# A change to a kernel

A Trainium2 kernel in raw Bass. Each change is traced through the code before it is run; then its result is given, and at the end why.

## The inputs

From the reference program:

~~~python
D_MODEL = 1024
BATCH = 1
SEQ = 512
DEPTH = 1
CHUNK = 64
Q_BLOCK = 128
N_MEM = 256
EPS = 1e-6
SB_HD = 128
SB_HEADS = D_MODEL // SB_HD
SB_W = SB_HEADS * SB_HD
ML_HEADS = 4
ML_HD = D_MODEL // ML_HEADS
ML_W = ML_HEADS * ML_HD
X_HEADS = 4
X_HD = D_MODEL // X_HEADS
X_W = X_HEADS * X_HD
CONV_W = 4
D_FF = 4 * D_MODEL
N_BRANCH = 3
IN_SIZES = (SB_W, SB_W, SB_W, ML_W, ML_W, ML_W, ML_W, ML_HEADS, ML_HEADS, X_W, N_BRANCH * D_MODEL)
IN_SPLITS = tuple(int(v) for v in np.cumsum(IN_SIZES)[:-1])
N_IN = int(sum(IN_SIZES))
GRID_W = 64
CTX_LEN = 256
N_BRANCH_2 = 4
MIX_WIDTH = D_MODEL // N_BRANCH_2
POOL_WINDOWS = (2, 4, 8, 16)
POOL_GROUPS = len(POOL_WINDOWS)
FNET_GROUPS = 4
HYENA_ORDER = 2
HYENA_BANDS = 16
HYENA_POS_DIM = 1 + 2 * HYENA_BANDS
HYENA_FILTER_HIDDEN = 64
HYENA_DECAY_TARGET = 1e-2
HYENA_FAST_DECAY = 0.3
HYENA_SLOW_DECAY = 1.5
HYENA_DECAY_SHIFT = 0.05
SHORT_CONV = 3
NA_HEAD_DIM = 64
NA_HEADS = MIX_WIDTH // NA_HEAD_DIM
NA_WIN_H = 8
def setup_inputs(seed=0):
    out = dict(first_inputs(seed))
    for name, value in second_inputs(seed + 1).items():
        if name != "x":
            out[name + "_2"] = value
    return out
def setup_inputs(seed=0):
    import zlib
    import numpy as np
    out = dict(_drawn_inputs(seed))
    spreads = {}
    factors = {'g_mix': 4.226,
     'b_gate': 8.0,
     'conv_b': 64.0,
     'ml_norm_g': 8.0,
     'g_mem': 8.0,
     'q_norm_g': 8.0,
     'k_norm_g': 8.0,
     'g_mlp': 3.335,
     'ctx_2': 6.533,
     'c_ctx_2': 3.08,
     'b_mod_2': 8.0,
     'norm1_g_2': 8.0,
     'norm2_g_2': 40.668,
     'pool_scale_2': 59.437,
     'hyena_conv_b_2': 29.659,
     'hyena_filt_w1_2': 6.187,
     'hyena_filt_b1_2': 8.0,
     'hyena_filt_w2_2': 5.972,
     'hyena_filt_b2_2': 8.0,
     'hyena_filt_w3_2': 5.218,
     'hyena_filt_b3_2': 39.774,
     'hyena_freq_2': 8.0,
     'na_rpb_2': 200.0,
     'ffn_conv_b_2': 200.0,
     'final_norm_g_2': 25.722}
    for name, (base, spread) in spreads.items():
        noise = np.random.default_rng([zlib.crc32(name.encode()), seed]).standard_normal(out[name].shape)
        drawn = base * np.exp(spread * noise) if base else spread * noise
        out[name] = jnp.asarray(drawn.astype(out[name].dtype))
    for name, factor in factors.items():
        out[name] = (out[name] * factor).astype(out[name].dtype)
    return out
~~~

## The kernel

This version passes the check below. Parts that the changes do not touch are left out, as marked.

~~~python
from contextlib import ExitStack
import numpy as np
import concourse.bass as bass
from concourse import mybir
F32 = mybir.dt.float32
F32R = mybir.dt.float32r
ALU = mybir.AluOpType
ACT = mybir.ActivationFunctionType
AX = mybir.AxisListType.X
P = 128
D = 1024
KT = D // P
S = 512
TT = S // P
M = 256
MT = M // P
EPS = 1e-6
SB_HEADS, SB_HD = 8, 128
ML_HEADS, ML_HD = 4, 256
X_HEADS, X_HD = 4, 256
FF_TILES = 4 * D // P
MIX = 256
GATES2 = 4
NA_HEADS, NA_HD = 4, 64
GRID = 64
# ... lines 26 to 30 left out
SLOTS = 4
# ... lines 32 to 37 left out
COL_AT, NCOLS = {}, 0
# ... lines 39 to 47 left out
class Counter:
    def __init__(self, sem, step=1):
        self.sem, self.step, self.n = sem, step, 0
# ... lines 51 to 72 left out
        self.prog, self.n, self.chunks = prog, n, chunks
        self.bodies, self.per, self.base, self.marks, self.heads = {}, {}, {}, {}, {}
class Engine:
    def __init__(self, prog, sem):
        self.prog, self.steps, self.counter = prog, [], Counter(sem)
    def do(self, emit, *waits, counter=None):
# ... lines 79 to 81 left out
        for w in waits:
# ... lines 83 to 86 left out
        if loop:
            waits = [w for w in waits if isinstance(w, Last) or w.loop is loop]
        def step(e, j):
            newest = {}
            for w in waits:
                back = 0
                if isinstance(w, Last):
                    if w.pending:
                        if w.name not in w.pending.marks:
                            continue
                        back, w = 1, w.pending.marks[w.name]
                    elif w.event is None:
                        continue
                    else:
                        w = w.event
                value, at = w.value(j, loop, back), w.reached(loop, back)
                if w.counter not in newest or at > newest[w.counter][0]:
                    newest[w.counter] = at, value
            for c, (_, value) in newest.items():
                if not isinstance(value, int) or value > 0:
                    e.wait_ge(c.sem, value)
            emit(e, j).then_inc(counter.sem, counter.step)
# ... lines 109 to 113 left out
class Program:
    def __init__(self):
        self.loop, self.marks, self.chunk = None, {}, 0
# ... lines 117 to 124 left out
    def mark(self, name, event):
        (self.loop.marks if self.loop else self.marks)[name] = event
        return event
    def last(self, name):
        if self.loop is None:
            return Last(self.marks.get(name))
        if name in self.loop.marks:
            return Last(self.loop.marks[name])
        return Last(self.marks.get(name), pending=self.loop, name=name)
    def loop_of(self, n, chunks, describe):
        if n == 0:
            return
        loop = self.loop = Loop(self, n, chunks)
        first = self.chunk
        describe()
        assert self.chunk == first + chunks and chunks % SLOTS == 0
        self.chunk = first + chunks * n
        self.loop = None
        for counter, per in loop.per.items():
            counter.n = loop.base[counter] + per * n
        self.marks.update(loop.marks)
        for engine, body in loop.bodies.items():
            def run(e, _, body=body, engine=engine):
                heads = {}
                for w in loop.heads.get(engine, []):
                    heads[w.counter] = max(heads.get(w.counter, 0), w.value(0, None))
                for c, value in heads.items():
                    if value > 0:
                        e.wait_ge(c.sem, value)
                if n == 1:
                    for s in body:
                        s(e, 0)
                else:
                    with e.Fori(0, n) as j:
                        for s in body:
                            s(e, j)
            engine.steps.append(run)
class Machine:
    def __init__(self, nc, total_chunks, stream):
        self.nc, self.prog, self.total, self.stream, self.loaded = nc, Program(), total_chunks, stream, 0
        sem = nc.alloc_semaphore
        self.pe, self.act, self.dve = (Engine(self.prog, sem(n)) for n in ("pe_done", "act_done", "dve_done"))
# ... lines 167 to 174 left out
        self.bank = [nc.alloc_psum_tensor(f"bank{b}", [P, 512], F32) for b in range(8)]
    def place(self, name, kib, shape, dtype=F32):
        return self.nc.alloc_sbuf_tensor_at(name, shape, dtype, offset=self.base + int(kib * 1024))
# ... lines 178 to 185 left out
    def take(self, matmuls, *waits, later=None):
# ... lines 187 to 193 left out
        return self.pe.do(lambda e, j: matmuls(e, j, self.whi[slot], self.wlo[slot]),
                          self.chunk_event(self.lo_split, c), *waits, counter=self.used)
# ... lines 196 to 231 left out
    def fetch(self, name, dst, src, *waits):
        self.load_chunks(self.prog.chunk + SLOTS)
        return self.sp.do(lambda e, j: e.dma_start(dst, src), *waits, counter=Counter(self.nc.alloc_semaphore(name), 16))
    def bank_free(self, b):
        return self.prog.last(f"bank{b} free")
    def free_bank(self, b, event):
        self.prog.mark(f"bank{b} free", event)
    def product_tile(self, b, hi, lo, *waits, cols=S, later=None):
        def mm(e, j, whi, wlo):
            out = self.bank[b][:, 0:cols]
            for k in range(KT):
                w = slice(k * P, (k + 1) * P)
                e.matmul(out, whi[:, w], hi[:, k, 0:cols], start=(k == 0), stop=False)
                e.matmul(out, whi[:, w], lo[:, k, 0:cols], start=False, stop=False)
                i = e.matmul(out, wlo[:, w], hi[:, k, 0:cols], start=False, stop=(k == KT - 1))
            return i
        return self.take(mm, self.bank_free(b), *waits, later=later)
    def before_group(self):
        self.split_high(self.prog.chunk + LEAD)
    def product_group(self, hi, lo, ready, cols=S):
        c, slots = self.prog.chunk, [(self.prog.chunk + i) % SLOTS for i in range(4)]
        self.prog.chunk += 4
        waits = [Event(self.lo_split, c + i + 1) for i in range(4)] + [self.bank_free(b) for b in slots]
        def mm(k, slot):
            def one(e, j):
                out, w = self.bank[slot][:, 0:cols], slice(k * P, (k + 1) * P)
                e.matmul(out, self.whi[slot][:, w], hi[:, k, 0:cols], start=(k == 0), stop=False)
                e.matmul(out, self.whi[slot][:, w], lo[:, k, 0:cols], start=False, stop=False)
                return e.matmul(out, self.wlo[slot][:, w], hi[:, k, 0:cols], start=False, stop=(k == KT - 1))
            return one
        for k in range(KT - 1):
            for slot in slots:
                self.pe.do(mm(k, slot), ready[k], *waits)
                waits = []
        used = [(slot, self.pe.do(mm(KT - 1, slot), ready[KT - 1], counter=self.used)) for slot in slots]
        for i in range(4, 4 + LEAD):
            if c + i < self.total:
                self.split_high(c + i)
        return used
    def product_rows(self, banks, hi, lo, k0, nk, width, total_k, *waits, later=None):
        def mm(e, j, whi, wlo):
            for t, b in enumerate(banks):
                tok = slice(t * P, (t + 1) * P)
                out = self.bank[b][:, 0:width]
                for n in range(nk):
                    k, w = k0 + n, slice(n * width, (n + 1) * width)
                    e.matmul(out, hi[:, k, tok], whi[:, w], start=(k == 0), stop=False)
                    e.matmul(out, lo[:, k, tok], whi[:, w], start=False, stop=False)
                    i = e.matmul(out, hi[:, k, tok], wlo[:, w], start=False, stop=(k == total_k - 1))
            return i
        if k0 == 0:
            waits = (*waits, *(self.bank_free(b) for b in banks))
        return self.take(mm, *waits, later=later)
    def split(self, hi, lo, src, *waits):
        a = self.act.do(lambda e, j: e.activation(hi(j), src(j), ACT.Copy), *waits)
        return self.dve.do(lambda e, j: e.tensor_tensor(lo(j), src(j), hi(j).bitcast(F32), ALU.subtract), a)
def program(nc, t):
# ... lines 289 to 291 left out
    prog, last, mark, place, bank = m.prog, m.prog.last, m.prog.mark, m.place, m.bank
    consts = place("consts", 48, [P, len(CONSTS), P])
    cols = place("cols", 53.5, [P, NCOLS])
    small = place("small", 55, [P, 256])
    C = {n: consts[:, i, :] for i, n in enumerate(CONSTS)}
    ident, ones = C["ident"], C["ones"]
    epsc = small[:, 255:256]
    def col(name, i=0):
        return cols[:, COL_AT[name] + i:COL_AT[name] + i + 1]
    hhi, hlo = place("hhi", 56, [P, KT, S], F32R), place("hlo", 72, [P, KT, S], F32R)
# ... lines 302 to 306 left out
    mod_row_sb, mod_row_x = place("mod_row_sb", 183.25, [P, 256]), place("mod_row_x", 203, [P, 256])
    mod = place("mod", 206.625, [P, 48, 2])
# ... lines 309 to 313 left out
    eps_set = dve.do(lambda e, j: e.memset(epsc, EPS))
    class Norm:
        def __init__(self, name, src, n, at, bufs=2, sums=7):
            self.name, self.src, self.n, self.bank, self.squared = name, src, n, sums, []
            self.sq = [place(f"{name}_sq{i}", at + i * n / 256, [P, n]) for i in range(bufs)]
            self.r = place(f"{name}_r", at + bufs * n / 256, [P, n])
        def square(self, k, *ready):
            q = self.sq[k % len(self.sq)]
            self.squared.append((k, act.do(lambda e, j: e.activation(q[:], self.src[:, k, 0:self.n], ACT.Square),
                                           *ready, last(f"{self.name} sq{k % len(self.sq)} read"))))
        def add(self):
            k, a = self.squared.pop(0)
            q = self.sq[k % len(self.sq)]
            self.sum = pe.do(lambda e, j: e.matmul(bank[self.bank][:, 0:self.n], ones, q[:], start=(k == 0), stop=(k == KT - 1)),
                             a, got_consts, m.bank_free(self.bank))
            mark(f"{self.name} sq{k % len(self.sq)} read", self.sum)
        def root(self):
            n, r = self.n, self.r
            a = act.do(lambda e, j: e.activation(r[:], bank[self.bank][:, 0:n], ACT.Sqrt, bias=epsc, scale=1.0 / D), self.sum, eps_set)
            m.free_bank(self.bank, a)
# ... lines 334 to 351 stand in the diff
    x = dve.do(lambda e, j: e.tensor_tensor(cact, csg, cin, ALU.mult), a)
    a = act.do(lambda e, j: e.activation(crhs[:, :, 0:2], cact, ACT.Copy), x)
    c_ready = dve.do(lambda e, j: e.tensor_tensor(crhs[:, :, 2:4], cact, crhs[:, :, 0:2].bitcast(F32), ALU.subtract), a)
    def mod_pair(b, row, at, *waits, later=None):
        for c in range(2):
            def mm(e, j, whi, wlo, c=c):
                for n in range(4):
                    k, w = 4 * c + n, slice(n * 256, (n + 1) * 256)
                    e.matmul(bank[b][0:4, 0:256], crhs[:, k, :], whi[:, w], start=(k == 0), stop=False, skip_group_check=True)
                    i = e.matmul(bank[b][0:2, 0:256], crhs[:, k, 0:2], wlo[:, w], start=False, stop=(k == KT - 1), skip_group_check=True)
                return i
            used = m.take(mm, c_ready, *([m.bank_free(b)] if c == 0 else []), later=later)
        made = []
        def copy():
            made.append(dve.do(lambda e, j: e.tensor_copy(row[0:4, :], bank[b][0:4, 0:256]), used, last("mod row read"), *waits))
        def turn():
            def both(e, j):
                for i in range(2):
                    ins = e.matmul(bank[b][:, 256 + 4 * i:260 + 4 * i], row[:, i * P:(i + 1) * P], ident[:, 0:4], start=True, stop=True)
                return ins
            made.append(mark("mod row read", pe.do(both, made[0], got_consts)))
        def add():
            m.free_bank(b, dve.do(lambda e, j: e.tensor_reduce(mod[:, bass.ds(at(j), 2), :], bank[b][:, 256:264].rearrange("p (t s w) -> p t w s", t=2, s=2),
                                                               AX, ALU.add), made[1]))
        return copy, turn, add
    def run_all(steps):
        for step in steps:
            step()
        steps.clear()
    def raw_tile(b, dst, *waits, on_act=None):
        w = m.product_tile(b, hhi, hlo, h_ready, later=on_act)
        store = lambda: m.free_bank(b, act.do(lambda e, j: e.activation(dst(j), bank[b][:], ACT.Copy), w, *waits))
        if on_act is None:
            store()
        else:
            on_act.append(store)
    def dve_now():
        return Event(dve.counter, dve.counter.n)
    def act_now():
        return Event(act.counter, act.counter.n)
    def pe_now():
        return Event(pe.counter, pe.counter.n)
    def used_now():
        return Event(m.used, m.used.n)
    norm = Norm("norm_mix", x0, S, 136)
# ... lines 397 to 401 left out
    h_tiles = norm.tiles(hhi, hlo, lambda k: col("g_mix", k), None)
# ... lines 403 to 411 left out
    def tiles_to(dst, scale, hi, lo, base=0, cols_=S, count=SLOTS):
# ... lines 413 to 419 left out
        for k0 in range(0, KT, nk):
            w = m.product_rows(list(range(toks)), hi, lo, k0, nk, width, KT, h_ready)
        for tt in range(toks):
            m.free_bank(tt, store(tt, bank[tt][:, 0:width], w))
    for u, (b, w) in enumerate(m.product_group(hhi, hlo, h_tiles)):
        m.free_bank(b, act.do(lambda e, j, u=u, b=b: e.activation(q[:, u, :], bank[b][:], ACT.Copy, scale=SB_HD ** -0.5), w, h_ready))
# ... lines 426 to 438 left out
    def sb_head():
        ks = dve.do(lambda e, j: e.tensor_copy(kst[:], k_[:, j, :]), sb_in, last("sb kst read"))
# ... lines 441 to 444 left out
        on_act = []
# ... lines 446 to 471 left out
        copy, turn, add = mod_pair(2, mod_row_sb, lambda j: j * 2, later=on_act)
# ... lines 473 to 484 left out
    def stored_gates(first, raw, bhi, blo, bias, sig=sig, prod=prod):
        y_ready, raw_in = dve_now(), act_now()
        def body():
            for u in range(SLOTS):
                b, half = prog.chunk % 4, u % 2
# ... lines 490 to 492 left out
                if first:
                    x = dve.do(lambda e, j, b=b, u=u, half=half: e.tensor_tensor(resid[:, j * SLOTS + u, :], bank[b][:], sig[half][:], ALU.mult), w, g)
                    m.free_bank(b, x)
                else:
                    x = dve.do(lambda e, j, b=b, half=half: e.tensor_tensor(prod[:], bank[b][:], sig[half][:], ALU.mult), w, g, last("prod read"))
                    m.free_bank(b, x)
                    mark("prod read", dve.do(lambda e, j, u=u: e.tensor_tensor(resid[:, j * SLOTS + u, :], resid[:, j * SLOTS + u, :], prod[:], ALU.add), x))
                mark(f"sig{half} read", x)
        prog.loop_of(2, SLOTS, body)
    def colj(name, i):
        return cols[:, bass.ds(i + COL_AT[name], 1)]
    stored_gates(True, resid, yhi, ylo, lambda i: colj("b_gate", i))
    sb_done = used_now()
    mqk = place("ml_qk", 104, [P, 2 * KT, S])
    mq, mk = mqk[:, 0:KT, :], mqk[:, KT:2 * KT, :]
    hm = place("ml_hm", 120, [P, ML_HEADS, TT, ML_HD])
    mv = place("ml_v", 136, [P, TT, ML_HEADS, ML_HD + 1])
    wgt = place("ml_w", 152.25, [P, 1280])
    pmat = place("ml_p", 157.25, [P, 1280])
    kst2 = place("ml_kst", 162.25, [P, 2, S])
# ... lines 513 to 519 stand in the diff
    mgate = place("ml_gate", 174.5, [P, KT, S])
    hst = place("ml_hst", 152.25, [P, TT, ML_HD])
    rows = [place(f"ml_row{i}", 156.25 + 2 * i, [P, S]) for i in range(2)]
    ml_sig = [place(f"ml_sig{i}", 162.25 + 2 * i, [P, S]) for i in range(2)], place("ml_prod", 166.25, [P, S])
    mhi, mlo = place("ml_yhi", 104, [P, KT, S], F32R), place("ml_ylo", 136, [P, KT, S], F32R)
    for i in range(2):
        zero = dve.do(lambda e, j, i=i: e.memset(pad[i][:, 0:3], 0.0), sb_done)
    onescol = dve.do(lambda e, j: e.memset(mv[:, :, :, ML_HD:ML_HD + 1], 1.0), sb_done)
    bi = prog.chunk % 4
    wi = m.product_tile(bi, hhi, hlo, h_ready)
    bf = prog.chunk % 4
    wf = m.product_tile(bf, hhi, hlo, h_ready)
    f1 = act.do(lambda e, j: e.activation(r_f[:], bank[bf][:], ACT.Identity, bias=col("b_f")), wf, sb_done)
    i1 = act.do(lambda e, j: e.activation(r_i[:], bank[bi][:], ACT.Identity, bias=col("b_i")), wi, sb_done)
# ... lines 534 to 536 left out
    a = act.do(lambda e, j: e.activation(r_t[:], r_t[:], ACT.Exp, scale=-1.0), a)
    a = act.do(lambda e, j: e.activation(r_t[:], r_t[:], ACT.Ln, bias=1.0), a)
    x = dve.do(lambda e, j: e.scalar_tensor_tensor(r_f[:], r_f[:], 0.0, r_t[:], ALU.min, ALU.subtract), a)
    x1 = dve.do(lambda e, j: e.memset(r_a[:], 1.0), sb_done)
    x = dve.do(lambda e, j: e.tensor_tensor_scan(r_t[:], r_a[:], r_f[:], 0.0, ALU.mult, ALU.add), x, x1)
    x = dve.do(lambda e, j: e.tensor_tensor(r_i[:], r_i[:], r_t[:], ALU.subtract), x)
    x = dve.do(lambda e, j: e.tensor_tensor_scan(r_f[:], r_a[:], r_i[:], 0.0, ALU.mult, ALU.max), x)
    x = dve.do(lambda e, j: e.tensor_tensor(r_t[:], r_t[:], r_f[:], ALU.add), x)
    acol = small[:, 0:16].rearrange("p (t h) -> p t h", t=TT)
    gcol = small[:, 16:32].rearrange("p (t h) -> p t h", t=TT)
    gate_rows = x
    rows_in = act_now()
    def conv_tiles(dst, first):
        for u in range(SLOTS):
            b, p = prog.chunk % 4, u % 2
            w = m.product_tile(b, hhi, hlo, h_ready)
            a = act.do(lambda e, j, b=b, p=p: e.activation(pad[p][:, 3:S + 3], bank[b][:], ACT.Copy), w, zero, last(f"pad{p} read"))
            m.free_bank(b, a)
            x = dve.do(lambda e, j, u=u, p=p: e.tensor_scalar(acc[p][:], pad[p][:, 0:S], colj("conv_w", j * SLOTS + (u + first)),
                                                              colj("conv_b", j * SLOTS + (u + first)), ALU.mult, ALU.add), a, last(f"acc{p} read"))
            for tap in range(1, 4):
# ... lines 558 to 567 stand in the diff
        conv_tiles(mqk, 0)
        for u in range(2):
            act.do(lambda e, j, u=u: e.activation(mo[:, j * 2 + u, :], mo[:, j * 2 + u, :], ACT.Sigmoid), act_now())
    prog.loop_of(4, SLOTS, with_out_gates)
    conv_done = dve_now()
    for tt in range(TT):
        ta = pe.do(lambda e, j, tt=tt: e.transpose(bank[4][:, tt * P:(tt + 1) * P], r_i[:, tt * P:(tt + 1) * P], ident), gate_rows, m.bank_free(4))
        tg = pe.do(lambda e, j, tt=tt: e.transpose(bank[5][:, tt * P:(tt + 1) * P], r_t[:, tt * P:(tt + 1) * P], ident), gate_rows, m.bank_free(5))
    ac = act.do(lambda e, j: e.activation(acol, bank[4][:].rearrange("p (t c) -> p t c", t=TT)[:, :, 0:ML_HEADS], ACT.Copy), tg)
    m.free_bank(4, ac)
    gc = act.do(lambda e, j: e.activation(gcol, bank[5][:].rearrange("p (t c) -> p t c", t=TT)[:, :, 0:ML_HEADS], ACT.Exp, scale=-1.0), tg)
    m.free_bank(5, gc)
    ml_in = act_now()
    ssq = small[:, 32:48]
    den = small[:, 48:52]
    rden = small[:, 52:56]
    def ml_head():
        sl = dve.do(lambda e, j: e.tensor_copy(selst[:], consts[:, j + CONSTS.index("sel0"), :]), last("selst read"))
        ks = dve.do(lambda e, j: e.tensor_copy(kst2[:], mk[:, bass.ds(j * 2, 2), :]), conv_done, last("ml kst read"))
        mx = pe.do(lambda e, j: e.matmul(bank[3][:], selst[:], r_f[:], start=True, stop=True), sl, ml_in, m.bank_free(3))
# ... lines 588 to 596 left out
        on_act = []
# ... lines 598 to 601 left out
        for c in range(TT):
            a = act.do(lambda e, j, c=c: e.activation(wgt[:, diag(c)], dg[:, c, :], ACT.Exp, bias=small[:, bass.ds(j + c * 4, 1)]),
                       d, ac, last("wgt read"))
            if c < TT - 1:
                a = act.do(lambda e, j, c=c: e.activation(wgt[:, CUT[c] + P:CUT[c + 1]], bank[3][:, (c + 1) * P:S], ACT.Exp,
                                                          bias=small[:, bass.ds(j + c * 4, 1)]))
# ... lines 608 to 628 left out
        copy, turn, add = mod_pair(2, mod_row, lambda j: j * 2 + 16, later=on_act)
# ... lines 630 to 641 left out
    def ml_out():
        pairs = [mod_pair(i, mod_row, lambda j, i=i: j * 4 + (24 + 2 * i)) for i in range(2)]
        for hh in range(2):
# ... lines 645 to 648 left out
            for c in range(2):
                b = 4 + 2 * hh + c
                def turn(e, j, b=b, c=c):
                    for i in range(TT):
                        ins = e.transpose(bank[b][:, i * P:(i + 1) * P], hst[:, i, c * P:(c + 1) * P], ident)
                    return ins
                tr = pe.do(turn, x, m.bank_free(b))
                tile = lambda j, hh=hh, c=c: j * 4 + (2 * hh + c)
                y = dve.do(lambda e, j, c=c, b=b, tile=tile: e.scalar_tensor_tensor(rows[c][:], bank[b][:], colj("ml_norm_g", tile(j)), mo[:, tile(j), :],
                                                                                    ALU.mult, ALU.mult), tr, v_read, last(f"row{c} read"))
                m.free_bank(b, y)
                mark(f"row{c} read", m.split(lambda j, tile=tile: mhi[:, tile(j), :], lambda j, tile=tile: mlo[:, tile(j), :], lambda j, c=c: rows[c][:], y))
            mark("hst turned", tr)
            pairs[hh][1]()
            pairs[hh][2]()
    prog.loop_of(ML_HEADS // 2, SLOTS, ml_out)
    stored_gates(False, mgate, mhi, mlo, lambda i: colj("b_gate", i + 8), *ml_sig)
    ml_done = used_now()
    mem = place("x_mem", 104, [P, KT, M])
    memhi, memlo = place("x_memhi", 112, [P, KT, M], F32R), place("x_memlo", 120, [P, KT, M], F32R)
    xk = place("x_k", 128, [P, KT, M])
# ... lines 670 to 676 stand in the diff
    xp = place("x_p", 186, [P, TT, M])
    xpt = place("x_pt", 190, [P, MT, S])
# ... lines 679 to 749 stand in the diff
        qs = dve.do(lambda e, j: e.tensor_copy(xqst[:], xq[:, bass.ds(j * 2, 2), :]), rq_set, last("xqst read"))
        vs = dve.do(lambda e, j: e.tensor_copy(xvst[:], xv[:, :, bass.ds(j * X_HD, X_HD)]), last("xvst read"))
        for tt in range(TT):
            def logits(e, j, tt=tt):
                for k in range(2):
                    i = e.matmul(bank[4 + tt][:, 0:M], xqst[:, k, tt * P:(tt + 1) * P], xk[:, j * 2 + k, :], start=(k == 0), stop=(k == 1))
                return i
            lg = pe.do(logits, qs, m.bank_free(4 + tt))
            x = dve.do(lambda e, j, tt=tt: e.tensor_reduce(mxs[:, tt:tt + 1], bank[4 + tt][:, 0:M], AX, ALU.max), lg, last("mxs read"))
        mark("xqst read", lg)
        on_act = []
        for k in range(2):
            raw_tile(k, lambda j, k=k: xgate[:, j * 2 + k, :], mem_done, on_act=on_act)
        x = dve.do(lambda e, j: e.scalar_tensor_tensor(nb, mxs, -1.0, small[:, bass.ds(j * 4 + 68, 4)], ALU.mult, ALU.mult), x, last("nb read"))
        mark("mxs read", x)
        for tt in range(TT):
            a = act.do(lambda e, j, tt=tt: e.activation(xp[:, tt, :], bank[4 + tt][:, 0:M], ACT.Exp, bias=nb[:, tt:tt + 1],
                                                        scale=small[:, bass.ds(j * 4 + (68 + tt), 1)], accum_out=rsum[:, tt:tt + 1]), x, last("xp read"))
# ... lines 768 to 771 left out
        for tt in range(TT):
            x2 = dve.do(lambda e, j, tt=tt: e.tensor_scalar(xp[:, tt, :], xp[:, tt, :], rinv[:, tt:tt + 1], None, ALU.mult), x)
        for mt in range(MT):
            def turn(e, j, mt=mt):
                for tt in range(TT):
                    i = e.transpose(bank[4 + mt][:, tt * P:(tt + 1) * P], xp[:, tt, mt * P:(mt + 1) * P], ident)
                return i
# ... lines 779 to 782 left out
        copy, turn, add = mod_pair(2, mod_row_x, lambda j: j * 2 + 40, later=on_act)
# ... lines 784 to 796 left out
    prog.loop_of(X_HEADS, SLOTS, x_head)
    stored_gates(False, xgate, xhi, xlo, lambda i: colj("b_gate", i + 16))
    x_done = used_now()
    mixhi, mixlo = place("mixhi", 104, [P, KT, S], F32R), place("mixlo", 120, [P, KT, S], F32R)
    m.before_group()
    gated = dve_now()
    mix_tiles = [m.split(lambda j, k=k: mixhi[:, k, :], lambda j, k=k: mixlo[:, k, :], lambda j, k=k: resid[:, k, :], gated, x_done) for k in range(KT)]
    mix_ready = mix_tiles[-1]
    got_x = m.fetch("in_x_again", resid[:], t["xT"], mix_ready)
    gsc = small[:, 100:148]
    x = dve_now()
    for w in range(2):
        x = dve.do(lambda e, j, w=w: e.tensor_tensor(mod[:, :, w], mod[:, :, w], cols[:, COL_AT["b_mod"]:COL_AT["b_mod"] + 48], ALU.add), x)
    SH1, SC1, G1, SH2, SC2, G2 = range(0, 48, 8)
    for at, which, gain, scale in ((0, 0, "norm1_g", SC1), (8, 1, "norm1_g", SC1), (16, 0, "norm2_g", SC2)):
        mod_ready = dve.do(lambda e, j, at=at, which=which, gain=gain, scale=scale: e.scalar_tensor_tensor(
            gsc[:, at:at + 8], mod[:, scale:scale + 8, which], 1.0, cols[:, COL_AT[gain]:COL_AT[gain] + 8], ALU.add, ALU.mult), x)
    ctx = place("ctx", 136, [P, KT, M])
    chi, clo = place("ctxhi", 144, [P, KT, M], F32R), place("ctxlo", 152, [P, KT, M], F32R)
    kctx = place("kctx", 198.25, [P, 2, M])
# ... lines 817 to 823 stand in the diff
            b, w = group[i]
        else:
            b = prog.chunk % 4
            w = m.product_tile(b, mixhi, mixlo, mix_ready)
        if i in (1, 2):
            for k in range(4 * (i - 1), 4 * i):
                ctx_norm.square(k, got_ctx)
                ctx_norm.add()
        x = dve.do(lambda e, j, i=i, b=b: e.tensor_tensor(resid[:, i, :], bank[b][:], resid[:, i, :], ALU.add), w, got_x)
        m.free_bank(b, x)
        if i:
            norm.add()
        norm.square(i, x)
# ... lines 837 to 861 stand in the diff
    ft = [place(f"ff_t{i}", 172 + 2 * i, [P, S]) for i in range(2)]
    def up_tiles(ready, free, first=0, group=None):
        for u in range(SLOTS):
            b, p = prog.chunk % 4, u % 2
            if group:
                b, w = group[u]
            else:
                w = m.product_tile(b, hhi, hlo, ready)
            a = act.do(lambda e, j, b=b, p=p: e.activation(fr[p][:], bank[b][:], ACT.Relu), w, last(f"fr{p} read"))
            m.free_bank(b, a)
            x = dve.do(lambda e, j, p=p: e.tensor_tensor(ft[p][:], fr[p][:], fr[p][:], ALU.mult), a, last(f"ft{p} read"))
            mark(f"fr{p} read", x)
            mark(f"ft{p} read", m.split(lambda j, u=u: uhi[:, j * SLOTS + (first + u), :], lambda j, u=u: ulo[:, j * SLOTS + (first + u), :], lambda j, p=p: ft[p][:], x, free))
    def down(hi, lo, nk, ready, finish, beside=()):
        for n in range(nk // 2):
            def mm(e, j, whi, wlo, n=n):
                for o in range(4):
                    for kk in range(2):
                        k, w = 2 * n + kk, slice((kk * 4 + o) * P, (kk * 4 + o + 1) * P)
                        e.matmul(bank[o][:], whi[:, w], hi[:, k, :], start=(k == 0), stop=False)
# ... lines 882 to 890 left out
    for half in range(2):
# ... lines 892 to 902 left out
    norm = Norm("norm_tokens", resid, S, 182, bufs=4)
# ... lines 904 to 930 left out
    def sine(dst, ps, bias, *waits):
        f = cols[0:64, COL_AT["freq"]:COL_AT["freq"] + 1]
        x = dve.do(lambda e, j: e.tensor_scalar(fa[:], ps, bias, f, ALU.add, ALU.mult), *waits)
# ... lines 934 to 955 left out
        for tt in range(TT):
# ... lines 957 to 979 left out
        for tt in range(TT):
# ... lines 981 to 1005 left out
    h_tiles = norm.tiles(hhi, hlo, lambda k: gsc[:, k:k + 1], lambda k: mod[:, SH1 + k, 0:1], ff_done)
# ... lines 1007 to 1060 left out
    for i in range(14):
        if i == 0:
            group = m.product_group(hhi, hlo, h_tiles)
        for steps in list(beside) if i >= 3 else ():
# ... lines 1065 to 1071 left out
        if HY <= i < NQ:
            stored = act.do(lambda e, j, b=b: e.activation(hpad[:, 1:S + 1], bank[b][:], ACT.Copy), w, pad_zero, last("hpad read"))
            short_convolution(i - HY, stored)
        else:
            stored = act.do(lambda e, j, i=i, b=b: e.activation(pj[:, i, :], bank[b][:], ACT.Copy), w)
# ... lines 1077 to 1083 left out
    for k0 in (0, 4):
        w = m.product_rows([0, 1, 2, 3], hhi, hlo, k0, 4, MIX, KT, h_ready)
    for tt in range(TT):
        m.free_bank(tt, act.do(lambda e, j, tt=tt: e.activation(nv[:, tt, :], bank[tt][:, 0:MIX], ACT.Copy), w))
# ... lines 1088 to 1095 left out
    NE = 2 * ROWS - 2
    bias = place("na_bias", 178, [P, NA_HEADS, NE * GRID])
# ... lines 1098 to 1101 left out
    for tt in range(TT):
# ... lines 1103 to 1110 left out
    def position_chunk(s, n, parts, ready, later=None):
# ... lines 1112 to 1144 left out
    def hyena_order():
        turned = []
        for i, b in enumerate((2, 0)):
            def turn(e, j, i=i, b=b):
                for tt in range(TT):
                    ins = e.transpose(bank[b][:, tt * P:(tt + 1) * P], pj[:, HY + i, tt * P:(tt + 1) * P], ident)
                return ins
# ... lines 1152 to 1159 left out
        for dst in (zc, zs):
            on_act, used = [], []
# ... lines 1162 to 1179 left out
        def times(y, a1, b1, a2, b2, op, g, *waits):
            cs = lambda j: bass.ds(j * MIX, MIX)
            x = dve.do(lambda e, j: e.tensor_tensor(y[:, g, :], a1[:, g, :], b1[:, g, cs(j)], ALU.mult), *waits)
# ... lines 1183 to 1192 left out
        ready = product(zc, kr, zs, ks_, ALU.subtract, ych, ycl, yc)
        yield
        on_act = []
# ... lines 1196 to 1199 left out
        ready = product(zc, ks_, zs, kr, ALU.add, ysh, ysl, ys)
# ... lines 1201 to 1215 left out
    for hh in range(2):
        for i in range(2):
            q_zero = dve.do(lambda e, j, hh=hh, i=i: e.memset(qz[hh][i][:], 0.0), pj_done, spec_done)
    def mixers():
# ... lines 1220 to 1242 left out
        def outputs(hh, tq, probs):
            ph, at = slice(64 * hh, 64 * hh + 64), slice(tq * P, (tq + 1) * P)
            for b, k0, nk in ((6, 0, TT), (7, TT, MT)):
                def turn(e, j, b=b, k0=k0, nk=nk):
                    for k in range(nk):
                        ins = e.transpose(bank[b][:, k * P:(k + 1) * P], pr[:, (k0 + k) * P:(k0 + k + 1) * P], ident)
                    return ins
# ... lines 1250 to 1266 left out
        steps = [(hh, tq) for hh in range(2) for tq in range(TT)]
        scored = scores(*steps[0])
        for n, (hh, tq) in enumerate(steps):
# ... lines 1270 to 1285 left out
        m.split(lambda j, i=i: yhi2[:, i, :], lambda j, i=i: ylo2[:, i, :], lambda j, src=src: pj[:, src, :], *mixed, *mixed_pe)
# ... lines 1287 to 1319 left out
    norm = Norm("norm_ffn", resid, S, 138)
# ... lines 1321 to 1331 left out
    h_tiles = norm.tiles(hhi, hlo, lambda k: gsc[:, 16 + k:17 + k], lambda k: mod[:, SH2 + k, 0:1], merged)
# ... lines 1333 to 1340 left out
    def ffn_up(first, group=None):
# ... lines 1342 to 1371 left out
    norm = Norm("norm_final", resid, S, 192, bufs=4)
    def finish(group):
        def one(o, w):
            x = gated_add(G2, 4 * group + o, o, w)
            norm.square(4 * group + o, x)
            return x
        return one
    down(fhi, flo, FFN_TILES, f_ready, finish(0))
    down(fhi, flo, FFN_TILES, f_ready, finish(1), beside=[norm.add] * 4)
# ... lines 1381 to 1385 left out
    stored = []
# ... lines 1387 to 1403 left out
def stream_plan():
    plan = []
    full = list(range(KT))
    def tiles(w, first, n, ks=full):
        for i in range(n):
            plan.append((w, ks, first + i * P, P))
    def rows(w, first, width, n, k_tiles=KT):
        nk = CHUNK // width
        for i in range(n):
            for k0 in range(0, k_tiles, nk):
                plan.append((w, list(range(k0, k0 + nk)), first + i * width, width))
    sbq, sbk, sbv, mq, mk, mv, mo = (i * D for i in range(7))
    mi = 7 * D
    xq = mi + 2 * ML_HEADS
    gate = xq + D
    tiles("w_in", sbq, 8)
    tiles("w_in", sbk, 8)
    rows("w_in", sbv, 512, 2)
    for h in range(SB_HEADS):
        tiles("w_in", gate + h * P, 1)
        tiles("w_in", mo + h * P, 1)
        rows("w_mod", h * 256, 256, 1)
    tiles("w_sb_proj", 0, 8)
    tiles("w_i", 0, 1)
    tiles("w_f", 0, 1)
    rows("w_in", mv, 512, 2)
    tiles("w_in", mq, 8)
    tiles("w_in", mk, 8)
    for h in range(ML_HEADS):
        tiles("w_in", gate + D + h * ML_HD, 2)
# ... lines 1434 to 1443 stand in the diff
    tiles("w_x_proj", 0, 8)
    tiles("w_out", 0, 8)
    k_at = MIX * 6
    tiles("w_in_2", k_at, 2)
    rows("w_in_2", k_at + MIX, MIX, 1)
    for half in range(2):
        tiles("w_ff1", half * 2 * D, 16)
        for g in range(2):
            for n in range(FF_TILES // 4):
                k = half * (FF_TILES // 2) + 2 * n
                plan.append(("w_ff2", [k, k + 1], g * 512, 512))
    tiles("w_in_2", 0, 14)
    rows("w_in_2", k_at + MIX, MIX, 1)
    for mat in ("cos0", "sin0"):
        for n in range(2):
            plan.append((mat, "pairs", 2 * n, P))
    for mat in ("fcos", "fsin"):
        rows(mat, 0, 512, 1, TT)
# ... lines 1462 to 1479 left out
def shape_constants():
    f = np.float32
    r = np.arange(P)
    before = (r[:, None] < r[None, :])
# ... lines 1484 to 1498 left out
    lo, hi = np.clip(n[None] - win[:, None] // 2, 0, S), np.clip(n[None] - win[:, None] // 2 + win[:, None], 0, S)
# ... lines 1500 to 1511 left out
def kernel(**inputs):
# ... lines 1513 to 1517 left out
    def columns(v, n):
        return v.reshape(n, P).T
# ... lines 1520 to 1545 left out
    for dst, (name, ks, first, width) in zip(stream, plan):
# ... lines 1547 to 1574 left out
~~~

## The check

Each version is built for the chip and then run in the instruction-level simulator with its race detector on. The run must end, and the outputs must be finite and agree with the reference within bounds. A version can fail by a data race, a semaphore race, a deadlock, NaN or inf, wrong values, a read of memory that it has not written, or a refusal by the build. The simulator fills memory that was never written with NaN and refuses most reads of bytes that still belong to an earlier tile.

## Change 1, to the kernel above

~~~diff
--- before.py
+++ after.py
@@ -334,18 +334,30 @@
             self.rr = dve.do(lambda e, j: e.reciprocal(r[:], r[:]), a, got_cols)
         def tile(self, k, hi, lo, gain, shift, *waits):
             q, n, src, r, g = self.sq[k % len(self.sq)], self.n, self.src, self.r, gain(k)
+            s = None if shift is None else shift(k)
             x = dve.do(lambda e, j: e.scalar_tensor_tensor(q[:], src[:, k, 0:n], g, r[:], ALU.mult, ALU.mult),
                        self.rr, last(f"{self.name} sq{k % len(self.sq)} read"))
             if shift is None:
-                x = m.split(lambda j: hi[:, k, 0:n], lambda j: lo[:, k, 0:n], lambda j: q[:], x, *waits)
+                a = act.do(lambda e, j: e.activation(hi[:, k, 0:n], q[:], ACT.Copy), x, *waits)
             else:
-                s = shift(k)
                 a = act.do(lambda e, j: e.activation(hi[:, k, 0:n], q[:], ACT.Identity, bias=s), x, *waits)
-                x = dve.do(lambda e, j: e.scalar_tensor_tensor(lo[:, k, 0:n], q[:], s, hi[:, k, 0:n].bitcast(F32), ALU.add, ALU.subtract), a)
-            mark(f"{self.name} sq{k % len(self.sq)} read", x)
-            return x
-        def tiles(self, hi, lo, gain, shift, *waits):
-            return [self.tile(k, hi, lo, gain, shift, *waits) for k in range(KT)]
+            def low():
+                if shift is None:
+                    x = dve.do(lambda e, j: e.tensor_tensor(lo[:, k, 0:n], q[:], hi[:, k, 0:n].bitcast(F32), ALU.subtract), a)
+                else:
+                    x = dve.do(lambda e, j: e.scalar_tensor_tensor(lo[:, k, 0:n], q[:], s, hi[:, k, 0:n].bitcast(F32), ALU.add, ALU.subtract), a)
+                return mark(f"{self.name} sq{k % len(self.sq)} read", x)
+            return low
+        def tiles(self, hi, lo, gain, shift, *waits, after={}, ks=range(KT)):
+            events, low = [], None
+            for k in ks:
+                following = self.tile(k, hi, lo, gain, shift, *waits)
+                if low:
+                    events.append(low())
+                low = following
+                for step in after.get(k, ()):
+                    step()
+            return events + [low()]
     cin = cols[:, COL_AT["c"]:COL_AT["c"] + 16].rearrange("p (w k) -> p k w", w=2)
     cact, csg = (small[:, i:i + 16].rearrange("p (k w) -> p k w", w=2) for i in (184, 200))
     a = act.do(lambda e, j: e.activation(csg, cin, ACT.Sigmoid), got_cols)
@@ -513,7 +525,7 @@
     r_i, r_f, r_t, r_a = (place(n, at, [P, S]) for n, at in (("ml_i", 174.5), ("ml_f", 166.25), ("ml_t", 176.5), ("ml_a", 178.5)))
     pad = [place(f"ml_pad{i}", 152.25 + 2.25 * i, [P, S + 3]) for i in range(2)]
     acc = [place(f"ml_acc{i}", 156.75 + 2 * i, [P, S]) for i in range(2)]
-    csig = place("ml_csig", 160.75, [P, S])
+    csig = [place(f"ml_csig{i}", 160.75 + 2 * i, [P, S]) for i in range(2)]
     selst = place("ml_sel", 168.25, [P, P])
     dg = place("ml_dg", 168.75, [P, TT, P])
     sqst = [place(f"ml_sq{i}", 170.75 + i, [P, ML_HD]) for i in range(2)]
@@ -558,10 +570,15 @@
                 x = dve.do(lambda e, j, u=u, p=p, tap=tap: e.scalar_tensor_tensor(
                     acc[p][:], pad[p][:, tap:tap + S], colj("conv_w", j * SLOTS + (u + first + 16 * tap)), acc[p][:], ALU.mult, ALU.add), x)
             mark(f"pad{p} read", x)
-            a = act.do(lambda e, j, p=p: e.activation(csig[:], acc[p][:], ACT.Sigmoid), x, last("csig read"))
-            x = dve.do(lambda e, j, u=u, p=p: e.tensor_tensor(dst[:, j * SLOTS + u, :], acc[p][:], csig[:], ALU.mult), a, sb_done)
-            mark(f"acc{p} read", x)
-            mark("csig read", x)
+            a = act.do(lambda e, j, p=p: e.activation(csig[p][:], acc[p][:], ACT.Sigmoid), x, last(f"csig{p} read"))
+            def finish(u=u, p=p, a=a):
+                x = dve.do(lambda e, j: e.tensor_tensor(dst[:, j * SLOTS + u, :], acc[p][:], csig[p][:], ALU.mult), a, sb_done)
+                mark(f"acc{p} read", x)
+                mark(f"csig{p} read", x)
+            if u:
+                finish_last()
+            finish_last = finish
+        finish_last()
     prog.loop_of(2, SLOTS, lambda: rows_to(hhi, hlo, 512, TT, lambda tt, ps, w: act.do(
         lambda e, j: e.activation(mv[:, tt, bass.ds(j * 2, 2), 0:ML_HD], ps.rearrange("p (h d) -> p h d", h=2), ACT.Copy), w, sb_done)))
     def with_out_gates():
@@ -670,7 +687,7 @@
     xv = place("x_v", 136, [P, MT, D])
     xq = place("x_q", 144, [P, KT, S])
     xhi, xlo = place("x_yhi", 144, [P, KT, S], F32R), place("x_ylo", 160, [P, KT, S], F32R)
-    xsq = place("x_sq", 176, [P, 2, S])
+    xsq = [place(f"x_sq{i}", 176 + 4 * i, [P, 2, S]) for i in range(2)]
     xsqk = place("x_sqk", 200, [P, 2, M])
     xqst = place("x_qst", 180, [P, 2, S])
     xvst = place("x_vst", 184, [P, MT, X_HD])
@@ -679,71 +696,68 @@
     xr = place("x_r", 194, [P, S])
     xs = [place(f"x_s{i}", 196 + 2 * i, [P, S]) for i in range(2)]
     got_mem = m.fetch("in_mem", mem[:], t["memT"], ml_done)
-    dve.do(lambda e, j: e.memset(mod_row_x[:], 0.0), ml_done)
-    mem_pairs = []
+    row_zero = dve.do(lambda e, j: e.memset(mod_row_x[:], 0.0), ml_done)
     norm = Norm("norm_mem", mem, M, 196)
-    for k in range(KT):
-        norm.square(k, got_mem)
-        if k % 2 == 0:
-            mem_pairs.append(mod_pair(k // 2, mod_row_x, lambda j, k=k: 32 + k, ml_done))
-        norm.add()
+    columns_of = None
+    for h in range(X_HEADS):
+        for k in range(2):
+            b = 2 * (h % 2) + k
+            raw_tile(b, lambda j, i=2 * h + k: xq[:, i, :], ml_done)
+            squared = act.do(lambda e, j, k=k, b=b, h=h: e.activation(xsq[h % 2][:, k, :], bank[b][:], ACT.Square), last(f"xsq{h % 2} read"))
+            m.free_bank(b, squared)
+        copy, turn, add = mod_pair(4, mod_row_x, lambda j, h=h: 32 + 2 * h, ml_done, row_zero)
+        if 1 <= h < 3:
+            for k in range(4 * (h - 1), 4 * h):
+                norm.square(k, got_mem)
+                norm.add()
+        if h == 2:
+            norm.root()
+        copy()
+        def columns(e, j, h=h):
+            for tt in range(TT):
+                for k in range(2):
+                    i = e.matmul(bank[5][:, tt:tt + 1], xsq[h % 2][:, k, tt * P:(tt + 1) * P], ones[:, 0:1], start=(k == 0), stop=(k == 1))
+            return i
+        c = mark(f"xsq{h % 2} read", pe.do(columns, squared, m.bank_free(5)))
+        m.free_bank(5, act.do(lambda e, j, h=h: e.activation(small[:, 68 + 4 * h:72 + 4 * h], bank[5][:, 0:TT], ACT.Sqrt, bias=epsc, scale=1.0 / X_HD), c))
+        turn()
+        add()
     m.before_group()
-    norm.root()
-    mem_tiles_ready = norm.tiles(memhi, memlo, lambda k: col("g_mem", k), None, ml_done)
-    mem_ready = dve_now()
-    for steps in mem_pairs:
-        for step in steps:
-            step()
-    def mem_tiles(dst, hi, lo, ready, scale=None):
-        for u in range(SLOTS):
-            b = prog.chunk % 4
-            w = m.product_tile(b, hi, lo, ready, cols=M)
-            m.free_bank(b, act.do(lambda e, j, u=u, b=b: e.activation(dst[:, SLOTS + u, :], bank[b][:, 0:M], ACT.Copy), w, ml_done))
-    for u, (b, w) in enumerate(m.product_group(memhi, memlo, mem_tiles_ready, cols=M)):
-        m.free_bank(b, act.do(lambda e, j, u=u, b=b: e.activation(xk[:, u, :], bank[b][:, 0:M], ACT.Copy), w, ml_done))
-    mem_tiles(xk, memhi, memlo, mem_ready)
-    def mem_rows():
-        for k0 in range(0, KT, 2):
-            w = m.product_rows([0, 1], memhi, memlo, k0, 2, 512, KT, mem_ready)
-        for tt in range(MT):
-            m.free_bank(tt, act.do(lambda e, j, tt=tt: e.activation(xv[:, tt, bass.ds(j * 512, 512)], bank[tt][:], ACT.Copy), w, ml_done))
-    prog.loop_of(2, SLOTS, mem_rows)
-    xk_done = act_now()
-    mem_done = used_now()
-    xgate = place("x_gate", 104, [P, KT, S])
+    mem_tiles = norm.tiles(memhi, memlo, lambda k: col("g_mem", k), None, ml_done)
+    mem_ready = mem_tiles[-1]
     gqk = small[:, 64:66]
     x = dve.do(lambda e, j: e.tensor_tensor(gqk, cols[:, COL_AT["q_norm_g"]:COL_AT["q_norm_g"] + 2],
                                             cols[:, COL_AT["k_norm_g"]:COL_AT["k_norm_g"] + 2], ALU.mult))
     gqk_set = dve.do(lambda e, j: e.tensor_scalar(gqk, gqk, X_HD ** -0.5, None, ALU.mult), x)
-    def x_norms(hh):
-        for k in range(2):
-            b = 2 * hh + k
-            raw_tile(b, lambda j, k=k, hh=hh: xq[:, j * 4 + (2 * hh + k), :], ml_done)
-            squared = act.do(lambda e, j, k=k, b=b: e.activation(xsq[:, k, :], bank[b][:], ACT.Square), last("xsq read"))
-            m.free_bank(b, squared)
-        a = act.do(lambda e, j: e.activation(xsqk[:], xk[:, bass.ds(j * 4 + 2 * hh, 2), :], ACT.Square), xk_done, last("xsqk read"))
+    group = m.product_group(memhi, memlo, mem_tiles, cols=M)
+    for i in range(KT):
+        b, w = group[i] if i < 4 else (prog.chunk % 4, m.product_tile(prog.chunk % 4, memhi, memlo, mem_ready, cols=M))
+        stored = act.do(lambda e, j, i=i, b=b: e.activation(xk[:, i, :], bank[b][:, 0:M], ACT.Copy), w, ml_done)
+        m.free_bank(b, stored)
+    def key_norm(h):
+        a = act.do(lambda e, j: e.activation(xsqk[:], xk[:, 2 * h:2 * h + 2, :], ACT.Square), stored, last("xsqk read"))
         def over_head(e, j):
             for k in range(2):
                 i = e.matmul(bank[4][:, 0:M], ones, xsqk[:, k, :], start=(k == 0), stop=(k == 1))
             return i
-        s_ = pe.do(over_head, a, m.bank_free(4))
-        mark("xsqk read", s_)
+        s_ = mark("xsqk read", pe.do(over_head, a, m.bank_free(4)))
         a = act.do(lambda e, j: e.activation(xr[:, 0:M], bank[4][:, 0:M], ACT.Sqrt, bias=epsc, scale=1.0 / X_HD), s_, last("xr read"))
         m.free_bank(4, a)
         x = dve.do(lambda e, j: e.reciprocal(xr[:, 0:M], xr[:, 0:M]), a)
         for k in range(2):
-            x = dve.do(lambda e, j, k=k: e.scalar_tensor_tensor(xk[:, j * 4 + (2 * hh + k), :], xk[:, j * 4 + (2 * hh + k), :], gqk[:, k:k + 1], xr[:, 0:M],
+            x = dve.do(lambda e, j, k=k: e.scalar_tensor_tensor(xk[:, 2 * h + k, :], xk[:, 2 * h + k, :], gqk[:, k:k + 1], xr[:, 0:M],
                                                                 ALU.mult, ALU.mult), x, gqk_set)
         mark("xr read", x)
-        def columns(e, j):
-            for tt in range(TT):
-                for k in range(2):
-                    i = e.matmul(bank[5][:, tt:tt + 1], xsq[:, k, tt * P:(tt + 1) * P], ones[:, 0:1], start=(k == 0), stop=(k == 1))
-            return i
-        c = pe.do(columns, squared, m.bank_free(5))
-        mark("xsq read", c)
-        m.free_bank(5, act.do(lambda e, j: e.activation(small[:, bass.ds(j * 8 + (68 + 4 * hh), 4)], bank[5][:, 0:TT], ACT.Sqrt, bias=epsc, scale=1.0 / X_HD), c))
-    prog.loop_of(X_HEADS // 2, SLOTS, lambda: [x_norms(hh) for hh in range(2)])
+    for half in range(2):
+        for k0 in range(0, KT, 2):
+            w = m.product_rows([2 * half, 2 * half + 1], memhi, memlo, k0, 2, 512, KT, mem_ready)
+            if k0 % 4 == 0:
+                key_norm(2 * half + k0 // 4)
+        for tt in range(MT):
+            b = 2 * half + tt
+            m.free_bank(b, act.do(lambda e, j, tt=tt, b=b, half=half: e.activation(xv[:, tt, half * 512:(half + 1) * 512], bank[b][:], ACT.Copy), w, ml_done))
+    mem_done = used_now()
+    xgate = place("x_gate", 104, [P, KT, S])
     rq_set = dve.do(lambda e, j: e.reciprocal(small[:, 68:84], small[:, 68:84]), act_now())
     mxs, nb, rsum, rinv = small[:, 84:88], small[:, 88:92], small[:, 92:96], small[:, 96:100]
     def x_head():
@@ -817,7 +831,6 @@
     vctx = place("vctx", 200.25, [P, MT, MIX])
     got_ctx = m.fetch("in_ctx", ctx[:], t["ctxT"], x_done, dve_now(), act_now())
     ctx_norm, norm = Norm("norm_ctx", ctx, M, 160, sums=6), Norm("norm_mlp", resid, S, 164)
-    ctx_tiles = []
     group = m.product_group(mixhi, mixlo, mix_tiles)
     for i in range(KT):
         if i < 4:
@@ -837,25 +850,23 @@
         if i == 2:
             ctx_norm.root()
         elif 3 <= i < 7:
-            for k in (2 * (i - 3), 2 * (i - 3) + 1):
-                ctx_tiles.append(ctx_norm.tile(k, chi, clo, lambda k: gsc[:, 8 + k:9 + k], lambda k: mod[:, SH1 + k, 1:2], mod_ready))
+            ctx_tiles = ctx_norm.tiles(chi, clo, lambda k: gsc[:, 8 + k:9 + k], lambda k: mod[:, SH1 + k, 1:2], mod_ready,
+                                       ks=(2 * (i - 3), 2 * (i - 3) + 1))
     norm.add()
     out_done = used_now()
     norm.root()
-    on_act, ctx_banks = [], (2, 3)
-    for i in range(2):
-        b = i
-        w = m.product_tile(b, chi, clo, ctx_tiles[-1], cols=M, later=on_act)
-        on_act.append(lambda i=i, b=b, w=w: m.free_bank(b, act.do(lambda e, j: e.activation(kctx[:, i, :], bank[b][:, 0:M], ACT.Copy), w)))
+    splits, stores, ctx_banks = [], [], (2, 3)
+    for b in range(2):
+        w = m.product_tile(b, chi, clo, ctx_tiles[-1], cols=M, later=splits)
+        stores.append(lambda b=b, w=w: m.free_bank(b, act.do(lambda e, j: e.activation(kctx[:, b, :], bank[b][:, 0:M], ACT.Copy), w)))
     for k0 in (0, 4):
-        w = m.product_rows(ctx_banks, chi, clo, k0, 4, MIX, KT, ctx_tiles[-1], later=on_act)
+        w = m.product_rows(ctx_banks, chi, clo, k0, 4, MIX, KT, ctx_tiles[-1], later=splits)
     for tt, b in enumerate(ctx_banks):
-        on_act.append(lambda tt=tt, b=b, w=w: m.free_bank(b, act.do(lambda e, j: e.activation(vctx[:, tt, :], bank[b][:, 0:MIX], ACT.Copy), w)))
-    on_act.pop(0)()
-    h_tiles = norm.tiles(hhi, hlo, lambda k: col("g_mlp", k), None, out_done)
+        stores.append(lambda tt=tt, b=b, w=w: m.free_bank(b, act.do(lambda e, j: e.activation(vctx[:, tt, :], bank[b][:, 0:MIX], ACT.Copy), w)))
+    splits[0]()
+    h_tiles = norm.tiles(hhi, hlo, lambda k: col("g_mlp", k), None, out_done,
+                         after={0: [splits[1]], 1: [stores[0]], 2: [splits[2]], 3: [stores[1], splits[3]], 4: [m.before_group], 5: stores[2:]})
     h_ready = h_tiles[-1]
-    run_all(on_act)
-    m.before_group()
     HALF = FF_TILES // 2
     uhi, ulo = place("ff_uhi", 104, [P, HALF, S], F32R), place("ff_ulo", 136, [P, HALF, S], F32R)
     fr = [place(f"ff_r{i}", 168 + 2 * i, [P, S]) for i in range(2)]
@@ -1434,10 +1445,11 @@
         rows("w_mod", 16 * P + h * 256, 256, 1)
     rows("w_mod", 24 * P, 256, 4)
     tiles("w_ml_proj", 0, 8)
-    rows("w_mod", 32 * P, 256, 4)
+    for h in range(X_HEADS):
+        tiles("w_in", xq + h * X_HD, 2)
+        rows("w_mod", 32 * P + h * 256, 256, 1)
     tiles("w_mem_kv", 0, 8)
     rows("w_mem_kv", D, 512, 2)
-    tiles("w_in", xq, 8)
     for h in range(X_HEADS):
         tiles("w_in", gate + 2 * D + h * X_HD, 2)
         rows("w_mod", 40 * P + h * 256, 256, 1)
~~~

### Trace

1. The diff, in order.
 - `Norm.tile` returns a closure `low`. `tiles` issues low(k-1) after tile(k), and gains `after` and `ks`.
 - `csig` becomes two tiles, at 160.75 and 162.75 KiB.
 - `conv_tiles` defers its last multiply by one trip.
 - `xsq` becomes two tiles, at 176 and 180.
 - The memory section is reordered and unrolled: q tiles with `mod_pair` on bank 4, column sums on bank 5, then `norm_mem`, keys, and values with `key_norm`.
 - `ctx_tiles` comes from `ctx_norm.tiles(..., ks=...)`.
 - The context stores and weight splits move into `after` of the `norm_mlp` tiles.
 - `stream_plan` interleaves the xq and w_mod chunks.

2. Norm tiles, two buffers. k=0 writes sq0 and issues the `hi` activation. k=1 writes sq1, then low(0) marks "sq0 read". k=2 writes sq0 with `last(f"{self.name} sq{k % len(self.sq)} read")`; is that mark already low(0)? Yes, low(0) ran in trip 1. For k=7, low(5) was issued in trip 6; low(7) follows the loop. low(k) waits on `a`, which waits on `x` and `*waits`, so the write to `lo` inherits the waits that `m.split` passed. `return mark(...)` yields the event, because `mark` returns it. Eight events reach `product_group` as `ready[0..7]`. Operands match the old instructions.

3. `conv_tiles`. u=0 issues taps and sigmoid into csig[0]. u=1 issues its own taps and sigmoid, then finish(0). u=2 rewrites acc[0] with `last(f"acc{p} read")`, and finish(0) has marked it. u=3 rewrites acc[1], marked by finish(1) in trip 2. finish(3) follows the loop. On the next loop trip, u=0 and u=1 take the pending marks, set by finish(2) and finish(3). `finish` binds u, p and a as defaults, so late binding does no harm.

4. Does csig[1], 162.75 to 164.75, cover something live? `r_f` starts at 166.25, and acc ends at 160.75. `kst2` spans 162.25 to 166.25 and is written in `ml_head` with `conv_done`, a `dve_now()` taken after the conv loop. The last reader of csig[1] is a DVE finish before that. The first writer follows pad fills that waited on `zero`, hence `sb_done`.

5. xsq[1] spans 180 to 184, exactly `xqst`. Can the DVE copy into `xqst` overtake the column matmul of h=3? The copy waits on `rq_set`, which waits on `act_now()`, past the Sqrt of h=3, which waits on `c`, the PE read of xsq[1]. Ordered. Both xsq tiles also lie on `mgate` (174.5 to 190.5), whose reader lines are left out. The printed lines make each gate multiply wait on `g` and then free the bank. The raw tiles for h=0 wait on banks 0 and 1 being free, and the squares follow their stores.

6. Chunks. Each h takes two product tiles and one `mod_pair`. `mod_pair` takes two chunks of four 256-wide pieces. The plan gives two xq tiles, then `rows("w_mod", 32 * P + h * 256, 256, 1)`, which is two chunks at four k tiles each. Four heads use 16 chunks, the old total of 8+8, so the slot phase is unchanged. Then w_mem_kv: four by group, four by tile, then 2×4 row chunks, matching the plan. `mod` columns 32+2h are 32 to 39, as before.

7. Banks. Raw tiles use 0,1 for even h and 2,3 for odd; `squared` overwrites the store's free mark and is the later ACT read. Bank 4: `mod_pair` waits for its free mark and `add` sets it before the next h. `key_norm` takes bank 4 after that and frees it at its Sqrt. Bank 5 waits on the previous Sqrt. Bank 7 sums start at h=1, after `got_mem`, and root follows all eight adds, k=0..3 and 4..7. In `group[i] if i < 4 else (prog.chunk % 4, ...)` the index is evaluated before the take advances it. Row products on banks 0,1 then 2,3 wait for the key stores.

8. Is there a cycle at h=1? ACT: raw stores, squares, norm squares, column Sqrt. PE: raw products, mod products, norm adds, columns, turn. A norm square waits on an add two squares back; an add waits on its own square; columns wait on `squared`, earlier on ACT; turn waits on the DVE copy, which waits on the mod products. At h=2 root waits on the last add. No edge runs backward.

9. Data of the memory section.
 - `xq` (144 to 160) covers `ml_row` tiles read by DVE splits. Its stores wait on `ml_done`, whose products needed those splits.
 - `mod_row_x` is zeroed first, and the copies wait on `row_zero`.
 - `xsqk` at 200 clears norm_mem's r at 198 to 199.
 - In `key_norm` the DVE rewrites xk after Square, PE sum, Sqrt and reciprocal. `k0 // 4` gives 0 and 1 per half, so heads 0 to 3 each occur once.
 - `x_head` reads xk on PE after `qs`, a later DVE instruction, and xv after `rq_set`, which waited on every ACT store.
 - `xgate` waits on `mem_done`.

10. Tail of the block. The `splits` list must hold four entries, one per take; `take`'s body is left out. The old `on_act.pop(0)()` ran a split first, consistent with one entry per take. `stores` holds four, and `stores[2:]` the two vctx copies. ACT order: splits[0], hi0, splits[1], hi1, stores[0], hi2, splits[2], hi3, stores[1], splits[3], hi4, `before_group`, hi5, the last stores. Does a store or split wait on something behind it? They wait on the four ctx products, which need `ctx_tiles[-1]` and their own weight splits, not h tiles. `before_group` still follows the fourth split. Banks 0 to 3 are re-marked free before the ff group is described.

11. `ctx_tiles` for i=6 holds k=6,7. The final event is low(7), later than every earlier DVE low, and its ACT wait covers all of chi. `gsc` and `mod` come in through `mod_ready`.

12. No fault stands. The riskiest new access is xsq[1] sharing bytes with `xqst`, closed by `rq_set` waiting on `act_now()`; next is the four-entry `splits` list, whose maker is unprinted. The forecast is a pass.

Verdict before the run: it passes the check (chance of passing: 86 in 100).

### Result

The version passed the check.

## Why change 1 passed

A near version failed with a data race:

~~~text
RaceCondition: Single-core race (core 0)
WRITE(mod_row_x_73) without proper synchronization with prior op WRITE(mod_row_x_73) which is DVE instruction #361, but this WRITE is only synchronized with DVE instructions through #359.
Prior Instruction I-11580 : DVE Memset wait:S[chunk_used]>=122 out=[dt.float32@mod_row_x_73_set:[[256, 128], [1, 256]]] mode=Const constant=0  update:S[dve_done]++1
Current Instruction I-11583 : DVE TensorCopy wait:S[pe_done]>=200 out=[dt.float32@mod_row_x_73_set:[[256, 4], [1, 256]]] in=[dt.float32@bank4_set:[[512, 4], [1, 256]]]  update:S[dve_done]++1
~~~

From that version to this one:

~~~diff
--- before.py
+++ after.py
@@ -697,5 +697,5 @@
     xs = [place(f"x_s{i}", 196 + 2 * i, [P, S]) for i in range(2)]
     got_mem = m.fetch("in_mem", mem[:], t["memT"], ml_done)
-    dve.do(lambda e, j: e.memset(mod_row_x[:], 0.0), ml_done)
+    row_zero = dve.do(lambda e, j: e.memset(mod_row_x[:], 0.0), ml_done)
     norm = Norm("norm_mem", mem, M, 196)
     columns_of = None
@@ -706,5 +706,5 @@
             squared = act.do(lambda e, j, k=k, b=b, h=h: e.activation(xsq[h % 2][:, k, :], bank[b][:], ACT.Square), last(f"xsq{h % 2} read"))
             m.free_bank(b, squared)
-        copy, turn, add = mod_pair(4, mod_row_x, lambda j, h=h: 32 + 2 * h, ml_done)
+        copy, turn, add = mod_pair(4, mod_row_x, lambda j, h=h: 32 + 2 * h, ml_done, row_zero)
         if 1 <= h < 3:
             for k in range(4 * (h - 1), 4 * h):
~~~

The place that broke in the near version was the first write over a fresh zero fill. `row_zero` clears all 128 partitions of `mod_row_x`. The DVE copy in `mod_pair` then overwrites partitions 0 to 3, and `turn` feeds the whole tile to the PE. Both writers sit on DVE, and the message shows that the checker does not take queue order alone as ordering for this pair.

The near version called `mod_pair(4, mod_row_x, ..., ml_done)` without the memset's event. Its message pairs I-11580, the memset (DVE #361, `out` of 128 partitions), with I-11583, the copy from `bank4_set` into four partitions, which is synchronized with DVE only through #359. The added `row_zero` wait on `dve_done` closes that gap. Later heads inherit it, because DVE has already waited past #361.

The old memset line stood in the passing kernel without a captured event. There the copies ran after `norm.root()` and `norm.tiles(...)`, whose multiplies wait on `self.rr`, a DVE event issued after the memset. The change moved the h=0 copy ahead of any norm work, since that begins at `1 <= h < 3`, and so removed this cover. The rule comes from the message; the cover is read from the code.

The trace in hindsight. The forecast was right. Step 9 decided it: "`mod_row_x` is zeroed first, and the copies wait on `row_zero`", which is exactly the line the near version lacked. Step 12 nevertheless ranked `xsq[1]` sharing bytes with `xqst` as riskiest; the near run puts a fault at the zero fill instead.

Step 9 also says `xq` (144 to 160) "covers `ml_row` tiles": the second ends at 160.25, so its last 0.25 KiB lies outside. The closing by `ml_done` is unaffected.

Step 11 says that `gsc` comes in through `mod_ready`. In `tile` the `*waits` reach only the ACT instruction that writes `hi`. The DVE multiply that reads `gsc` waits on `self.rr`, a DVE event issued after `mod_ready`, so the access is still ordered.

Step 5 on the `mgate` readers and step 10 on one `splits` entry per take rested partly on left-out lines; the pass shows no fault there in the simulator. Behaviour on a chip was not run.

To carry over. When a reordering moves the first partial write of a tile up to just behind its zero fill on the same engine, check that this write is still ordered behind the fill, for example by a wait on the fill's own event, since the work that used to lie between may have carried the wait.
